# A change to a kernel

A Trainium2 kernel in Tile for eight cores. Each change is traced through the code before it is run; then its result is given, and at the end why.

## The inputs

From the reference program:

~~~python
D_MODEL = 1024
BATCH = 1
SEQ = 512
DEPTH = 1
N_HEADS = 8
HEAD_DIM = 64
ATTN_WIDTH = N_HEADS * HEAD_DIM
Q_BLOCK = 128
CONV_WIDTH = D_MODEL // 2
CONV_KERNEL = 31
N_EXPERTS = 32
TOP_K = 4
D_EXPERT = D_MODEL
SWIGLU_LIMIT = 7.0
SWIGLU_ALPHA = 1.702
MOE_BLOCK = 128
RMS_EPS = 1e-5
LN_EPS = 1e-5
N_MOD = 6
COL_SIZES = (CONV_WIDTH, CONV_WIDTH,
             ATTN_WIDTH, ATTN_WIDTH, ATTN_WIDTH,
             N_HEADS,
             D_MODEL, D_MODEL)
IN_COLS = sum(COL_SIZES)
kernel_name = "hybrid_conv_fox_moe_block"
_drawn_inputs = setup_float32
def setup_float32(seed: int = 0) -> dict:
    key = jax.random.key(0)
    ks = jax.random.split(key, 24)
    f32 = jnp.float32
    L, D = DEPTH, D_MODEL
    def nrm(k, shape, fan_in, mult=1.0):
        return jax.random.normal(k, shape, f32) * (mult * fan_in ** -0.5)
    return {
        "x": jax.random.normal(ks[0], (BATCH, SEQ, D), f32),
        "c": jax.random.normal(ks[1], (BATCH, D), f32),
        "w_ada": nrm(ks[2], (L, D, N_MOD * D), D, 0.5),
        "b_ada": 0.02 * jax.random.normal(ks[3], (L, N_MOD * D), f32),
        "norm1_g": 1.0 + 0.05 * jax.random.normal(ks[4], (L, D), f32),
        "w_in": nrm(ks[5], (L, D, IN_COLS), D),
        "b_forget": jax.random.uniform(ks[6], (L, N_HEADS), f32, 1.0, 4.0),
        "conv_w": nrm(ks[7], (L, CONV_KERNEL, CONV_WIDTH), CONV_KERNEL),
        "conv_b": 0.02 * jax.random.normal(ks[8], (L, CONV_WIDTH), f32),
        "conv_ln_g": 1.0 + 0.05 * jax.random.normal(ks[9], (L, CONV_WIDTH), f32),
        "conv_ln_b": 0.02 * jax.random.normal(ks[10], (L, CONV_WIDTH), f32),
        "w_conv_out": nrm(ks[11], (L, CONV_WIDTH, D), CONV_WIDTH),
        "w_attn_out": nrm(ks[12], (L, ATTN_WIDTH, D), ATTN_WIDTH),
        "w_out": nrm(ks[13], (L, D, D), D),
        "norm2_g": 1.0 + 0.05 * jax.random.normal(ks[14], (L, D), f32),
        "w_router": nrm(ks[15], (L, D, N_EXPERTS), D),
        "b_router": 0.01 * jax.random.normal(ks[16], (L, N_EXPERTS), f32),
        "w_exp_in": nrm(ks[17], (L, N_EXPERTS, D, 2 * D_EXPERT), D),
        "b_exp_in": 0.02 * jax.random.normal(ks[18], (L, N_EXPERTS, 2 * D_EXPERT), f32),
        "w_exp_out": nrm(ks[19], (L, N_EXPERTS, D_EXPERT, D), D_EXPERT),
        "b_exp_out": 0.02 * jax.random.normal(ks[20], (L, N_EXPERTS, D), f32),
        "final_g": 1.0 + 0.05 * jax.random.normal(ks[21], (D,), f32),
    }
def setup_float32(seed=0):
    import zlib
    import numpy as np
    out = dict(_drawn_inputs(seed))
    spreads = {}
    factors = {'norm1_g': 4.135,
     'conv_b': 6.753,
     'conv_ln_g': 5.32,
     'conv_ln_b': 23.459,
     'b_router': 14.196,
     'b_exp_in': 8.0,
     'b_exp_out': 24.911,
     'norm2_g': 3.296}
    for name, (base, spread) in spreads.items():
        noise = np.random.default_rng([zlib.crc32(name.encode()), seed]).standard_normal(out[name].shape)
        drawn = base * np.exp(spread * noise) if base else spread * noise
        out[name] = __import__('jax').numpy.asarray(drawn.astype(out[name].dtype))
    for name, factor in factors.items():
        out[name] = (out[name] * factor).astype(out[name].dtype)
    return out
def setup_inputs():
    return {k: jnp.asarray(v).astype(jnp.bfloat16) for k, v in setup_float32(0).items()}
~~~

## The kernel

This version passes the check below. Parts that the changes do not touch are left out, as marked.

~~~python
import ml_dtypes
import numpy as np
import concourse.bass as bass
from concourse import mybir
BF = mybir.dt.bfloat16
F32 = mybir.dt.float32
AF = mybir.ActivationFunctionType
OP = mybir.AluOpType
AX = mybir.AxisListType
GROUPS = [list(range(8))]
AXES = ("core_a", "core_b", "hbm")
P = 128
DBG = None
WARM1 = 6
SMAX = float(1.0 / (1.0 + np.exp(-1.702 * 7.0)))
def input_shard_spec():
    return {
        "w_ada": (None, None, AXES),
        "b_ada": (None, AXES),
        "b_forget": (None, AXES),
        "conv_w": (None, None, AXES),
        "conv_b": (None, AXES),
        "w_exp_in": (None, AXES, None, None),
        "b_exp_in": (None, AXES, None),
        "w_exp_out": (None, AXES, None, None),
    }
def _constants():
    i = np.arange(P)
    ident = np.eye(P)
    neg = np.where(i[None, :] > i[:, None], -1e30, 0.0)
    tri = (i[:, None] <= i[None, :]).astype(np.float32)
    ones = np.ones((P, P))
    iota = np.broadcast_to((i + 1.0)[None, :], (P, P))
    ident2 = (i[:, None] % 64 == np.arange(64)[None, :]).astype(np.float32)
    sel = (16 * np.arange(4)[None, :, None] + (i % 16)[:, None, None] == np.arange(64)[None, None, :]).reshape(P, 256)
    return np.concatenate([ident, neg, tri, ones, iota, ident2, sel], 1).astype(ml_dtypes.bfloat16)
def kernel(tc, ins, outs):
    nc = tc.nc
    dbg = DBG or (lambda *a: None)
    V, A, T, G, Y = nc.vector, nc.scalar, nc.tensor, nc.gpsimd, nc.sync
    cdram = nc.inline_tensor(_constants(), "kconst")
# ... lines 42 to 44 left out
    with ExitStack() as st:
        cp = st.enter_context(tc.tile_pool(name="const", bufs=1))
        dp = st.enter_context(tc.tile_pool(name="dram", bufs=1, space=bass.MemoryType.DRAM))
        ps1 = ExitStack()
        ps = ps1.enter_context(tc.tile_pool(name="ps", bufs=8, space=bass.MemoryType.PSUM))
        sched = st.enter_context(tc.manual_schedule())
        wp = st.enter_context(tc.tile_pool(name="wexp", bufs=14))
        stage = ExitStack()
        p1 = stage.enter_context(tc.tile_pool(name="p1", bufs=1))
        def bank(dt=F32):
            return ps.tile([P, 512] if dt == F32 else [P, 1024], dt, tag="b", name="b")
        def chunk(name, dt=BF):
            return wp.tile([P, 4096] if dt == BF else [P, 2048], dt, tag="w", name=name)
        def after(dma, *insts):
            for i in insts:
                tc.add_manual_dep(dma.ins, i.ins.name, mybir.DependencyInfo(mybir.DependencyClass.Sync, mybir.DependencyReason.DATA), reason="queue pacing")
            return dma
        A.preload_act_table_set("natural_log_exp_and_others")
        mTt = cp.tile([P, 8, 6], F32, name="mT")
        rcc = p1.tile([P, 4, 64], BF, name="rcc")
        rca = p1.tile([P, 4, 64], BF, name="rca")
        rg = p1.tile([P, 8, 2, 64], BF, name="rg")
        hall = cp.tile([P, 4, 1024], BF, name="hall")
        gl = cp.tile([P, 4, 4], F32, name="gl")
        ex1 = ExitStack()
        cc = ex1.enter_context(tc.collective(replica_groups=GROUPS, shared_outs=[mTt[:], rcc[:], rca[:], rg[:], hall[:], gl[:]], sems=6))
        def send(i, dst, src, **k):
            inc = cc.remote_dma_broadcast_einops(dst, src, remote_sem=cc.sems[i], **k)
            return lambda: cc.wait_inc(cc.sems[i], inc, acquire=[dst])
        c8 = cp.tile([P, 8], BF, name="c8")
        A.dma_start(out=c8[:], in_=ins["c"][0].rearrange("(k p) -> p k", p=P))
        bada = cp.tile([P, 6], BF, name="bada")
        A.dma_start(out=bada[:], in_=ins["b_ada"][0].rearrange("(k p) -> p k", p=P))
        wada = []
        for h in range(2):
            t = chunk("wada")[:, 0:3072].rearrange("p (k f) -> p k f", k=4)
            Y.dma_start(out=t, in_=ins["w_ada"][0, 512 * h:512 * (h + 1), :].rearrange("(k p) f -> p k f", p=P))
            wada.append(t)
        kc = cp.tile([P, 960], BF, name="kc")
        A.dma_start(out=kc[:], in_=cdram[:, :])
        ident, neg, tri, ones, iota = (kc[:, 128 * j:128 * (j + 1)] for j in range(5))
        ident2 = kc[:, 640:704]
        sel64 = kc[:, 704:960].rearrange("p (q f) -> p q f", q=4)
        xt = chunk("xt").rearrange("p (t d) -> p t d", t=4)
        xr = ins["x"][0].rearrange("(t p) d -> p t d", p=P)
        for t in range(4):
            Y.dma_start(out=xt[:, t], in_=xr[:, t])
        ones32 = cp.tile([P, P], F32, name="ones32")
        G.memset(ones32[:], 1.0)
        vecs = cp.tile([16, P], BF, name="vecs")
        G.dma_start(out=vecs[0:8], in_=ins["norm1_g"][:, :].rearrange("o (k p) -> (o k) p", p=P))
        G.dma_start(out=vecs[8:16], in_=ins["norm2_g"][:, :].rearrange("o (k p) -> (o k) p", p=P))
        cb = p1.tile([P, 1], BF, name="cb")
        for o in range(2):
            G.dma_start(out=cb[64 * o:64 * o + 64], in_=ins["conv_b"][:, :].rearrange("o p -> p o"))
        bfg = p1.tile([P, 1], BF, name="bfg")
        G.dma_start(out=bfg[:], in_=ins["b_forget"][:, :].to_broadcast([P, 1]))
        lnv = p1.tile([8, P], BF, name="lnv")
        G.dma_start(out=lnv[0:4].rearrange("q (r p) -> q r p", p=16), in_=ins["conv_ln_g"][0].rearrange("(r q p) -> q r p", q=4, p=16))
        G.dma_start(out=lnv[4:8].rearrange("q (r p) -> q r p", p=16), in_=ins["conv_ln_b"][0].rearrange("(r q p) -> q r p", q=4, p=16))
        cwv = p1.tile([16, P], BF, name="cwv")
        G.memset(cwv[:], 0.0)
        cwr = ins["conv_w"][0]
        G.dma_start(out=cwv[0:16, 0:64], in_=cwr[0:31:2, :])
        G.dma_start(out=cwv[0:15, 64:128], in_=cwr[1:31:2, :])
        ck = chunk("wz")
        cs_ = chunk("ws")
        cg = chunk("wg")
        kf = lambda t, o, n: t[:, o:o + 8 * n].rearrange("p (k f) -> p k f", k=8)
        wzq, wzu, wzv, wzg0 = kf(ck, 0, P), kf(ck, 1024, P), kf(ck, 2048, 65), kf(ck, 2568, P)
        wsq, wsl, wsu, wzg1 = kf(cs_, 0, P), kf(cs_, 1024, P), kf(cs_, 2048, P), kf(cs_, 3072, P)
        wsv, wsg0, wsg1 = kf(cg, 0, 65), kf(cg, 520, P), kf(cg, 1544, P)
        win = ins["w_in"][0].rearrange("(k p) f -> p k f", p=P)
        win_dmas = []
        for t, dst, src, n in ((wzq, 0, 1024, 64), (wzq, 64, 1536, 64), (wzv, 64, 2560, 1), (wzv, 0, 2048, 64), (wzu, 64, 512, 64), (wzu, 0, 0, 64),
                               (wzg0, 0, 2568, 128), (wzg1, 0, 3592, 128)):
            win_dmas.append(Y.dma_start(out=t[:, :, dst:dst + n], in_=win[:, :, bass.ds(pid * n + src, n)]))
        w1t, w2t, exp_d = [], [], []
        for e in range(4):
            w1 = ins["w_exp_in"][0, e].rearrange("(k p) f -> p k f", p=P)
            w2 = ins["w_exp_out"][0, e].rearrange("(k p) f -> p k f", p=P)
            pieces = {}
            for h in range(2):
                for g in range(2):
                    t = chunk("w1").rearrange("p (k f) -> p k f", k=8)
                    c0 = g * 1024 + h * 512
                    exp_d.append((Y, t, w1[:, :, c0:c0 + 512]))
                    pieces[h, g] = t
            w1t.append(pieces)
            l2 = []
            for h in range(2):
                t = chunk("w2").rearrange("p (k f) -> p k f", k=4)
                exp_d.append((Y, t, w2[:, 4 * h:4 * h + 4, :]))
                l2.append(t)
            w2t.append(l2)
        exp_i = iter(exp_d)
        def load(n, *gate):
            for _ in range(n):
                _y, t, src = next(exp_i)
                d = Y.dma_start(out=t, in_=src)
                if gate:
                    after(d, *gate)
        vh = p1.tile([P, 4, P], BF, name="vh")
        G.memset(vh[:], 1.0)
        vl = p1.tile([P, 4, P], BF, name="vl")
        G.memset(vl[:], 0.0)
        apad = p1.tile([P, 272], BF, name="apad")
        G.memset(apad[:], 0.0)
        ec = cp.tile([P, 8], F32, name="ec")
        A.activation(ec[:], c8[:], AF.Exp, scale=-1.0)
        V.tensor_scalar(ec[:], ec[:], 1.0, None, OP.add)
        V.reciprocal(ec[:], ec[:])
        V.tensor_tensor(ec[:], ec[:], c8[:], OP.mult)
        sT = cp.tile([P, 8, 2], BF, name="sT")
# ... lines 159 to 166 left out
        m6 = cp.tile([P, 6], F32, name="m6")
        V.tensor_reduce(m6[:], pm[:, 0:24].rearrange("p (h j t) -> p j h t", h=2, t=2), AX.XY, OP.add)
        im6 = V.tensor_add(m6[:], m6[:], bada[:])
        after(win_dmas[0], im6)
# ... lines 171 to 173 left out
        i32 = cp.tile([P, P], F32, name="i32")
        V.tensor_copy(i32[:], ident)
        def warm(n):
            b = bank()
            for _ in range(n):
                T.matmul(b[:], ident, kc[:, 0:512], start=True, stop=True)
        xT = chunk("xT").rearrange("p (k f) -> p k f", k=8)
        ss = p1.tile([P, 4], F32, name="ss")
        junkA = p1.tile([P, 1024], BF, name="junkA", tag="t1")
        junkV = p1.tile([P, 1024], BF, name="junkV", tag="t2")
        for t in range(4):
# ... lines 185 to 188 left out
            if t < 3:
                (A.copy if t == 1 else V.tensor_copy)(xT[:, :, 128 * t:128 * (t + 1)], tb)
            else:
                V.tensor_copy(xT[:, 0:4, 128 * t:128 * (t + 1)], tb[:, 0:4])
                A.copy(xT[:, 4:8, 128 * t:128 * (t + 1)], tb[:, 4:8])
            if t == 0:
                A.activation(junkA[:], xt[:, t], AF.Square, accum_out=ss[:, t:t + 1])
# ... lines 196 to 200 left out
        vT = cp.tile([P, 40], F32, name="vT")
# ... lines 202 to 207 left out
        mrow = p1.tile([8, 2, P], F32, name="mrow")
        mdram = dp.tile([8, 2, P], F32, name="mdram")
        sh2r = p1.tile([64, 8, P], F32, name="sh2r", tag="t6")
        g2b = cp.tile([P, 8, P], F32, name="g2b")
        cwS = cp.tile([P, 16], F32, name="cwS")
# ... lines 213 to 216 left out
        a1 = cp.tile([P, 8], F32, name="a1")
        V.scalar_tensor_tensor(a1[:], sc1, 1.0, vT[:, 0:8], OP.add, OP.mult)
        a2 = cp.tile([P, 8], F32, name="a2")
        shb = cp.tile([P, 8], BF, name="shb")
        shw = p1.tile([P, 8, P], BF, name="shw", tag="t3")
        A.copy(shb[:], sh1)
        for k in range(8):
            V.tensor_scalar(wsq[:, k], wzq[:, k], a1[:, k:k + 1], None, OP.mult)
        A.copy(mrow[:].rearrange("p j f -> p (j f)"), b[0:8, 0:256])
        Y.dma_start(out=mdram[:], in_=mrow[:])
        def branch_weights(name):
            t = chunk(name).rearrange("p (q d) -> p q d", q=4)
            d = []
            for q in range(4):
                d.append(Y.dma_start(out=t[:, q], in_=ins[name][0].rearrange("(r q p) d -> q r p d", q=4, p=16)[q]))
            return t, d
        wcv, wcv_d = branch_weights("w_conv_out")
        wat, wat_d = branch_weights("w_attn_out")
        Y.dma_start(out=sh2r[:], in_=mdram[:, 0].unsqueeze(0).to_broadcast([64, 8, P]))
        Y.dma_start(out=g2b[:], in_=mdram[:, 1].unsqueeze(0).to_broadcast([P, 8, P]))
        wo, wo_d = [], []
        for h in range(2):
            t = chunk("wo").rearrange("p (k d) -> p k d", k=4)
            wo_d.append(Y.dma_start(out=t, in_=ins["w_out"][0, 512 * h:512 * (h + 1)].rearrange("(k p) d -> p k d", p=P)))
            wo.append(t)
        sh2r = sh2r[:].rearrange("p k f -> p (k f)")
        g2b = g2b[:].rearrange("p k f -> p (k f)")
        for k in range(8):
            A.activation(wsv[:, k], wzv[:, k], AF.Copy, scale=a1[:, k:k + 1])
        A.activation(junkA[:], xt[:, 3], AF.Square, accum_out=ss[:, 3:4])
        A.copy(shw[:], sh1.unsqueeze(2).to_broadcast([P, 8, P]))
        for k in range(8):
            V.scalar_tensor_tensor(wsl[:, k], wzq[:, k], a1[:, k:k + 1], wsq[:, k], OP.mult, OP.subtract)
        V.scalar_tensor_tensor(junkV[:], xt[:, 2], 1.0, xt[:, 2], OP.mult, OP.mult, accum_out=ss[:, 2:3])
        V.tensor_scalar(ss[:], ss[:], 1.0 / 1024, 1e-5, OP.mult, OP.add)
        A.activation(ss[:], ss[:], AF.Ln)
        rs1 = p1.tile([P, 4], F32, name="rs1")
        A.activation(rs1[:], ss[:], AF.Exp, scale=-0.5)
        dgr = p1.tile([P, 4, P], F32, name="dgr", tag="dgr", bufs=2)
        for t in range(4):
            V.tensor_scalar(dgr[:, t], i32[:], rs1[:, t:t + 1], None, OP.mult)
        for k in range(8):
            A.activation(wsu[:, k], wzu[:, k], AF.Copy, scale=a1[:, k:k + 1])
        G.tensor_scalar(a2[:], sc2, 1.0, None, OP.add)
        G.tensor_tensor(a2[:], a2[:], vT[:, 8:16], OP.mult)
        wd = p1.tile([P, 16, P], BF, name="wd")
        for o, cw in ((0, cwT), (64, cwS[:])):
            G.tensor_tensor(wd[:, :, o:o + 64], ident2.unsqueeze(1).to_broadcast([P, 16, 64]), cw.unsqueeze(2).to_broadcast([P, 16, 64]), OP.mult)
        cbf = p1.tile([P, 1], F32, name="cbf")
        G.tensor_copy(cbf[:], cb[:])
        b1 = cp.tile([P, 2048], BF, name="b1")
        G.memset(b1[:], 0.0)
        tri32 = cp.tile([P, P], F32, name="tri32")
        G.tensor_copy(tri32[:], tri)
        brb = p1.tile([64, 32], BF, name="brb")
        G.dma_start(out=brb[:], in_=ins["b_router"][:, :].to_broadcast([64, 32]))
        wr = p1.tile([P, 8, 32], BF, name="wr")
        G.dma_start(out=wr[:], in_=ins["w_router"][0].rearrange("(k p) f -> p k f", p=P))
        b2 = p1.tile([32, 1024], BF, name="b2")
        G.dma_start(out=b2[:], in_=ins["b_exp_out"][0])
        fgb = cp.tile([64, 1024], BF, name="fgb")
        G.dma_start(out=fgb[:], in_=ins["final_g"][:].unsqueeze(0).to_broadcast([64, 1024]))
        for e in range(4):
            G.dma_start(out=b1[32 * e:32 * e + 1], in_=ins["b_exp_in"][0, e:e + 1, :])
        rowsel = cp.tile([P, 4, P], BF, name="rowsel")
        for e in range(4):
            G.tensor_copy(rowsel[:, e], ident[:, 32 * e:32 * e + 1].to_broadcast([P, P]))
        zb = cp.tile([P, 4], F32, name="zb")
        nzb = cp.tile([P, 4], F32, name="nzb")
        def zmm(b, w, start, stop):
            for k in range(8):
                T.matmul(b[:], w[:, k], xT[:, k], start=(start and k == 0), stop=(stop and k == 7))
        def zbias(wr_):
            b = bank()
            for k in range(8):
                T.matmul(b[:, 0:1], wr_[:, k], shb[:, k:k + 1], start=(k == 0), stop=(k == 7))
            return b
        bq = bank()
        zmm(bq, wsq, True, False)
        b0 = zbias(wzq)
        pv = bank()
        for t in range(4):
            for k in range(8):
                T.matmul(pv[:, 65 * t:65 * t + 65], xT[:, k, 128 * t:128 * (t + 1)], wsv[:, k], start=(k == 0), stop=(k == 7))
        zmm(bq, wsl, False, True)
        pvb = bank()
        for k in range(8):
# ... lines 304 to 306 left out
        rsb = p1.tile([P, 512], F32, name="rsb")
# ... lines 308 to 310 left out
        vb = p1.tile([P, 65], F32, name="vb")
# ... lines 312 to 314 left out
        vf = p1.tile([P, 4, 65], F32, name="vf")
        for t in range(4):
            V.scalar_tensor_tensor(vf[:, t], pv[:, 65 * t:65 * t + 65], rs1[:, t:t + 1], vb[:], OP.mult, OP.add)
        fa = p1.tile([P, 4], F32, name="fa")
        fl = p1.tile([P, 4], F32, name="fl")
# ... lines 320 to 323 left out
        tq = p1.tile([P, 512], F32, name="zt", tag="zt", bufs=3)
        HI = p1.tile([P, 512], BF, name="HI")
        LO = p1.tile([P, 512], BF, name="LO")
        qk1 = p1.tile([P, 1024], BF, name="qk1", tag="t3")
        qk2 = p1.tile([67, 1024], BF, name="qk2", tag="t1")
        QS, KS = qk1[:, 0:512], qk1[:, 512:1024]
        QH, KL = qk2[:, 0:512], qk2[:, 512:1024]
# ... lines 331 to 335 left out
        ls = p1.tile([P, 4], F32, name="ls")
# ... lines 337 to 344 left out
        nf = p1.tile([P, 4], F32, name="nf")
        nf3 = p1.tile([P, 4, 3], BF, name="nf3")
        rem = p1.tile([P, 4], F32, name="rem")
# ... lines 348 to 353 left out
        tu = p1.tile([P, 512], F32, name="zt", tag="zt", bufs=3)
# ... lines 355 to 367 left out
        sg = p1.tile([P, 512], F32, name="sg", tag="t4")
# ... lines 369 to 388 left out
        nm = p1.tile([P, 4], F32, name="nm")
        for i in range(4):
# ... lines 391 to 393 left out
            pe = p1.tile([P, 512], BF, name=f"pe{i}", tag=f"pe{i}")
# ... lines 395 to 399 left out
        sndc = p1.tile([64, 8, 64], BF, name="sndc")
        snda = p1.tile([64, 8, 64], BF, name="snda")
# ... lines 402 to 404 left out
        for i in range(4):
# ... lines 406 to 409 left out
            ptb = p1.tile([P, 512], BF, name=f"ptb{i}", tag=f"ptb{i}")
            V.tensor_copy(ptb[:, 0:n], pt[:, 0:n])
            ptbs.append(ptb)
        sgt = p1.tile([P, 8, 2, 64], BF, name="sgt")
        def gate_in(w, bz, bg):
            V.tensor_scalar(nzb[:, 2 + w:3 + w], bz[:, 0:1], -1.0, None, OP.mult)
            tg = p1.tile([P, 512], F32, name="zt", tag="zt", bufs=3)
            V.tensor_tensor(tg[:], bg[:], rsb[:], OP.mult)
            return tg
        def gate_act(w, tg):
            A.activation(tg[:], tg[:], AF.Exp, scale=-1.0, bias=nzb[:, 2 + w:3 + w])
            A.activation(tg[:], tg[:], AF.Ln, bias=1.0)
            return A.activation(sgt[:, :, w, :], tg[:].rearrange("p (s f) -> p s f", s=8), AF.Exp, scale=-1.0)
# ... lines 423 to 430 left out
        rcp = p1.tile([64, 512], F32, name="rcp", tag="t5")
# ... lines 432 to 449 left out
        mu = p1.tile([P, 64], F32, name="mu")
        V.tensor_scalar(mu[:], pmu[:, 0:64], 1.0 / 512, None, OP.mult)
        cen = p1.tile([P, 4, 64], F32, name="cen", tag="ptb0")
        V.tensor_tensor(cen[:], rcc[:], mu[:].unsqueeze(1).to_broadcast([P, 4, 64]), OP.subtract)
        sq = p1.tile([P, 4, 64], BF, name="sq")
# ... lines 455 to 464 left out
        rl = p1.tile([P, 64], F32, name="rl")
        V.tensor_scalar(rl[:], pvr[:, 0:64], 1.0 / 512, 1e-5, OP.mult, OP.add)
        A.activation(rl[:], rl[:], AF.Ln)
        A.activation(rl[:], rl[:], AF.Exp, scale=-0.5)
        tg1 = gate_in(1, b3_, bg1)
        V.tensor_tensor(cen[:], cen[:], rl[:].unsqueeze(1).to_broadcast([P, 4, 64]), OP.mult)
        V.tensor_tensor(cen[:], cen[:], lnT[:, 4:8].unsqueeze(2).to_broadcast([P, 4, 64]), OP.add)
        isg = gate_act(1, tg1)
        wgt = send(3, rg[:], sgt[:], rearrange="R p S g f -> S p R g f")
        load(3, isg)
        wgt()
        el = p1.tile([P, 4, 64], F32, name="el", tag="ptb1")
# ... lines 477 to 479 left out
        act = p1.tile([P, 4, 64], BF, name="act")
# ... lines 481 to 485 left out
        wr32 = p1.tile([P, 8, 32], F32, name="wr32")
        G.tensor_copy(wr32[:], wr[:])
        wra = p1.tile([P, 8, 32], F32, name="wra")
        G.tensor_tensor(wra[:], wr32[:], a2[:].unsqueeze(2).to_broadcast([P, 8, 32]), OP.mult)
        shr = p1.tile([P, 8, 64], F32, name="shr", tag="dgr", bufs=2)
        G.tensor_copy(shr[:], sh2.unsqueeze(2).to_broadcast([P, 8, 64]))
        xoT = p1.tile([P, 8, 64], F32, name="xoT")
# ... lines 493 to 500 left out
        m1 = p1.tile([P, 8, 64], F32, name="m1", tag="t1")
        m2 = p1.tile([P, 8, 64], F32, name="m2", tag="t2")
        mix = p1.tile([P, 8, 64], BF, name="mix", tag="pe0")
# ... lines 504 to 507 left out
        lb = p1.tile([64, 32], F32, name="lb")
        V.tensor_add(lb[:], plb[0:64, 0:32], brb[:])
        warm(3)
        x2 = p1.tile([P, 8, 64], F32, name="x2", tag="t4")
        ub = p1.tile([P, 8, 64], BF, name="ub", tag="pe1")
        sq2 = p1.tile([P, 8, 64], BF, name="sq2", tag="pe2")
        for h in range(4):
# ... lines 515 to 518 left out
            for d in (2 * h, 2 * h + 1):
                pd = px[:, 64 * d - 128 * h:64 * (d + 1) - 128 * h]
                V.scalar_tensor_tensor(x2[:, d], pd, g1[:, d:d + 1], xoT[:, d], OP.mult, OP.add)
                A.activation(ub[:, d], x2[:, d], AF.Copy, scale=a2[:, d:d + 1])
            V.tensor_tensor(sq2[:, 2 * h:2 * h + 2], x2[:, 2 * h:2 * h + 2], x2[:, 2 * h:2 * h + 2], OP.mult)
# ... lines 524 to 529 left out
        r2 = p1.tile([64, 1], F32, name="r2")
        V.tensor_scalar(r2[:], pr[0:64, 0:1], 1.0 / 1024, 1e-5, OP.mult, OP.add)
        A.activation(r2[:], r2[:], AF.Ln)
        A.activation(r2[:], r2[:], AF.Exp, scale=-0.5)
        h2s = p1.tile([64, 1024], BF, name="h2s")
        ih2 = V.scalar_tensor_tensor(h2s[:], put[0:64, :], r2[:], sh2r, OP.mult, OP.add)
        wh = send(4, hall[:], h2s[:], repeat="R (q p) f -> S (R p) q f", sizes={"q": 4})
        pl = bank()
        for k in range(8):
            T.matmul(pl[0:64, 0:32], x2[:, k, :], wra[:, k, :], start=(k == 0), stop=(k == 7))
        lg = p1.tile([64, 32], F32, name="lg")
        V.scalar_tensor_tensor(lg[:], pl[0:64, 0:32], r2[:], lb[:], OP.mult, OP.add)
        m8 = p1.tile([64, 8], F32, name="m8")
        V.max(m8[:], lg[:])
        nmx = p1.tile([64, 1], F32, name="nmx")
        V.tensor_scalar(nmx[:], m8[:, 0:1], -1.0, None, OP.mult)
        eg = p1.tile([64, 32], F32, name="egt")
        A.activation(eg[:], lg[:], AF.Exp, bias=nmx[:])
        A.preload_act_table_set("sigmoid_and_others")
        gs = p1.tile([64, 1], F32, name="gs")
        V.scalar_tensor_tensor(eg[:], lg[:], m8[:, 3:4], eg[:], OP.is_ge, OP.mult, accum_out=gs[:])
        V.reciprocal(gs[:], gs[:])
        gate = cp.tile([64, 32], F32, name="gate")
# ... lines 553 to 560 left out
        x2t = cp.tile([64, 1024], F32, name="x2t")
        x2hl = cp.tile([64, 2, 1024], BF, name="x2hl")
        b = bank()
        T.transpose(b[0:32, 0:64], gate[:], i32[0:64, 0:64])
        gT = p1.tile([32, 64], BF, name="gT")
        V.tensor_copy(gT[:], b[0:32, 0:64])
        for h in range(2):
            c = slice(512 * h, 512 * (h + 1))
            b = bank()
            T.matmul(b[0:64, :], gT[:], b2[:, c], start=True, stop=True)
            V.tensor_tensor(x2t[:, c], b[0:64, :], g2b[0:64, c], OP.mult)
            b = bank()
            for k in range(4):
# ... lines 574 to 577 left out
        ph = st.enter_context(tc.tile_pool(name="ph", bufs=1, space=bass.MemoryType.PSUM, reuse_waits="tile"))
        ps = st.enter_context(tc.tile_pool(name="ps2", bufs=2, space=bass.MemoryType.PSUM, reuse_waits="tile"))
        held = []
        for i in range(6):
            b = ph.tile([P, 512], F32, name=f"held{i}")
            T.matmul(b[:], ident, kc[:, 0:512], start=True, stop=True)
            held.append(b)
        mp = st.enter_context(tc.tile_pool(name="moe", bufs=1, reuse_waits="tile"))
        ind = mp.tile([P, 16], BF, name="ind")
        V.tensor_scalar(ind[:], gl[:].rearrange("p q e -> p (q e)"), 0.0, None, OP.is_gt)
        pp = bank()
        T.matmul(pp[:, 0:16], tri, ind[:], start=True, stop=False)
        for t in range(1, 4):
            T.matmul(pp[:, 4 * t:16], ones, ind[:, 0:16 - 4 * t], start=False, stop=(t == 3))
        pk = bank()
        for t in range(4):
            T.matmul(pk[:, 0:4], ones, ind[:, 4 * t:4 * t + 4], start=(t == 0), stop=(t == 3))
        cnt = mp.tile([1, 8], mybir.dt.int32, name="cnt")
        V.tensor_scalar(cnt[0:1, 0:4], pk[0:1, 0:4], 1.0, 128.0, OP.max, OP.min)
        pos = mp.tile([P, 4, 4], F32, name="pos")
        V.tensor_tensor(pos[:].rearrange("p q e -> p (q e)"), pp[:, 0:16], ind[:], OP.mult)
        dbg("pos", pos)
        ybs, sts, xgs, sgs = [], [], [], []
        ysum = mp.tile([P, 4, 1024], BF, name="ysum")
        rcq = [mp.tile([P, 4, 512], BF, name=f"rcq{c}") for c in range(2)]
        oall = [mp.tile([P, 4, 512], BF, name=f"oall{c}") for c in range(2)]
        cc = st.enter_context(tc.collective(replica_groups=GROUPS, shared_outs=[t[:] for t in rcq + oall], sems=4))
        def shapes():
            for e in range(4):
                n = nc.values_load(cnt[0:1, e:e + 1], engines=[mybir.EngineType.PE], min_val=1, max_val=128)
                T.move_shape([T.shape_register(e)], [[(1, n)]])
        def dyn(ap, e):
            return ap.shape_from_register(T.shape_register(e))
        def gather(e):
            cut = (lambda a: dyn(a, e)) if e else (lambda a: a)
            S = mp.tile([P, 4, P], BF, name="S", tag="S", bufs=2)
            Sg = mp.tile([P, 4, P], BF, name="Sg", tag="Sg", bufs=2)
            for q in range(4):
                V.tensor_scalar(S[:, q], iota, pos[:, q, e:e + 1], None, OP.is_equal)
            for q in range(4):
                G.tensor_scalar(Sg[:, q], S[:, q], gl[:, q, e:e + 1], None, OP.mult)
            xg = mp.tile([P, 8, P], BF, name="xg", tag="xg", bufs=2)
            for h in range(2):
                b = held[4 + h]
                for j in range(4):
                    d = 4 * h + j
                    for q in range(4):
                        T.matmul(cut(b[:, 128 * j:128 * (j + 1)]), hall[:, q, 128 * d:128 * (d + 1)], cut(S[:, q]), start=(q == 0), stop=(q == 3))
                A.copy(xg[:, 4 * h:4 * h + 4], b[:].rearrange("p (j f) -> p j f", j=4))
            sgs.append(Sg)
            xgs.append(xg)
        def expert(e, mid, between):
            Sg = sgs[e]
            xg = xgs[e]
            hm = mp.tile([P, 8, P], BF, name="hm", tag="hm", bufs=2)
            for h in range(2):
                if h:
                    mid()
                pg, pu = held[2 * h:2 * h + 2]
                for g, pp_ in ((0, pg), (1, pu)):
                    w = w1t[e][h, g]
                    for j in range(4):
                        o = pp_[:, 128 * j:128 * (j + 1)]
                        c0 = g * 1024 + h * 512 + 128 * j
                        T.matmul(dyn(o, e), b1[:, c0:c0 + 128], dyn(rowsel[:, e], e), start=True, stop=False)
                        for k in range(8):
                            T.matmul(dyn(o, e), w[:, k, 128 * j:128 * (j + 1)], dyn(xg[:, k], e), start=False, stop=(k == 7))
                sg_ = mp.tile([P, 512], F32, name="sg_", tag="sg_", bufs=2)
                A.activation(sg_[:], pg[:], AF.Sigmoid, scale=1.702)
                gm = mp.tile([P, 512], F32, name="gm", tag="gm", bufs=2)
                V.tensor_scalar(gm[:], pg[:], 7.0, None, OP.min)
                V.scalar_tensor_tensor(gm[:], sg_[:], SMAX, gm[:], OP.min, OP.mult)
                um = mp.tile([P, 512], F32, name="um", tag="um", bufs=2)
                V.tensor_scalar(um[:], pu[:], 7.0, -7.0, OP.min, OP.max)
                V.scalar_tensor_tensor(hm[:, 4 * h:4 * h + 4].rearrange("p j f -> p (j f)"), um[:], 1.0, gm[:], OP.add, OP.mult)
            b = bank(BF)
            for q in range(4):
                T.transpose(b[:, 128 * q:128 * (q + 1)], Sg[:, q], ident)
            sT_ = mp.tile([P, 4, P], BF, name=f"ST{e}")
            A.copy(sT_[:], b[:, 0:512].rearrange("p (q f) -> p q f", q=4))
            sts.append(sT_)
            between()
            yb = mp.tile([P, 1024], BF, name=f"yb{e}")
            ybs.append(yb)
            for c in range(2):
                cs = slice(512 * c, 512 * (c + 1))
                b = bank()
                for f in range(8):
                    T.matmul(b[:], hm[:, f, :], w2t[e][f // 4][:, f % 4, cs], start=(f == 0), stop=(f == 7))
                V.tensor_tensor(yb[:, cs], b[:], g2b[:, cs], OP.mult)
        def combine(c):
            cs = slice(512 * c, 512 * (c + 1))
            for q in range(4):
                b = held[4 + q] if q < 2 else bank()
                for e in range(3):
                    T.matmul(b[:], sts[e][:, q], ybs[e][:, cs], start=(e == 0), stop=(e == 2))
                (V.tensor_copy if q % 2 else A.copy)(ysum[:, q, cs], b[:])
        nothing = lambda: None
        gather(0)
        shapes()
        expert(0, nothing, lambda: gather(1))
        expert(1, nothing, lambda: gather(2))
        expert(2, nothing, lambda: gather(3))
        G.tensor_copy(x2hl[:, 0], x2t[:])
        G.tensor_tensor(x2hl[:, 1], x2t[:], x2hl[:, 0], OP.subtract)
        expert(3, lambda: combine(0), lambda: combine(1))
        A.preload_act_table_set("natural_log_exp_and_others")
        pz = held[4:6]
        waits = []
        for c in range(2):
            cs = slice(512 * c, 512 * (c + 1))
            for q in range(4):
                b = held[q]
                if q % 2 == 0:
                    T.matmul(b[:], ident, ysum[:, q, cs], start=True, stop=False)
                T.matmul(b[:], sts[3][:, q], ybs[3][:, cs], start=(q % 2 == 1), stop=True)
                if q % 2:
                    V.tensor_tensor(ysum[:, q, cs], b[:], ysum[:, q, cs], OP.add)
                else:
                    A.copy(ysum[:, q, cs], b[:])
            waits.append(send(c, rcq[c][:], ysum[:, :, cs], rearrange="R (S p) q f -> S (R p) q f", sizes={"p": 16}))
        for c in range(2):
            for w in range(2):
                T.matmul(pz[c][0:64, :], ident[0:64, 0:64], x2hl[:, w, 512 * c:512 * (c + 1)], start=(w == 0), stop=False)
        s3 = mp.tile([64, 2], F32, name="s3")
        jk = mp.tile([64, 1024], BF, name="jk")
        for c in range(2):
            waits[c]()
            for q in range(4):
                T.matmul(pz[c][0:64, :], sel64[:, q, :], rcq[c][:, q, :], start=False, stop=(q == 3))
            A.activation(jk[:, 512 * c:512 * (c + 1)], pz[c][0:64, :], AF.Square, accum_out=s3[:, c:c + 1])
        s4 = mp.tile([64, 1], F32, name="s4")
        V.tensor_add(s4[:], s3[:, 0:1], s3[:, 1:2])
        V.tensor_scalar(s4[:], s4[:], 1.0 / 1024, 1e-5, OP.mult, OP.add)
        A.activation(s4[:], s4[:], AF.Ln)
        A.activation(s4[:], s4[:], AF.Exp, scale=-0.5)
        ob = mp.tile([64, 1024], BF, name="ob")
        waits = []
        for c in range(2):
            cs = slice(512 * c, 512 * (c + 1))
            V.scalar_tensor_tensor(ob[:, cs], pz[c][0:64, :], s4[:], fgb[:, cs], OP.mult, OP.mult)
            waits.append(send(2 + c, oall[c][:], ob[:, cs], repeat="R (q p) f -> S (R p) q f", sizes={"q": 4}))
        o = outs[0][0].rearrange("(r q p) f -> r p q f", q=4, p=16)
        for c in range(2):
            waits[c]()
            for r in range(8):
                (Y if r % 2 else A).dma_start(out=o[r][:, :, 512 * c:512 * (c + 1)], in_=oall[c][16 * r:16 * (r + 1)])
~~~

## The check

Each version is built for the chip and then run in the instruction-level simulator with its race detector on. The run must end, and the outputs must be finite and agree with the reference within bounds. A version can fail by a data race, a semaphore race, a deadlock, NaN or inf, wrong values, a read of memory that it has not written, or a refusal by the build. The simulator fills memory that was never written with NaN and refuses most reads of bytes that still belong to an earlier tile. Tile gives a tile its slot at its first write; tiles of one tag take their slots in the order in which the code first writes them, while other ready work may be reordered; a deadlock over slots is found when the kernel is built.

## Change 1, to the kernel above

~~~diff
--- before.py
+++ after.py
@@ -12,6 +12,7 @@
 P = 128
 DBG = None
 WARM1 = 6
+CAP = 128.0
 SMAX = float(1.0 / (1.0 + np.exp(-1.702 * 7.0)))
 def input_shard_spec():
     return {
@@ -119,28 +120,25 @@
         for t, dst, src, n in ((wzq, 0, 1024, 64), (wzq, 64, 1536, 64), (wzv, 64, 2560, 1), (wzv, 0, 2048, 64), (wzu, 64, 512, 64), (wzu, 0, 0, 64),
                                (wzg0, 0, 2568, 128), (wzg1, 0, 3592, 128)):
             win_dmas.append(Y.dma_start(out=t[:, :, dst:dst + n], in_=win[:, :, bass.ds(pid * n + src, n)]))
-        w1t, w2t, exp_d = [], [], []
-        for e in range(4):
+        def expert_tiles(e):
             w1 = ins["w_exp_in"][0, e].rearrange("(k p) f -> p k f", p=P)
             w2 = ins["w_exp_out"][0, e].rearrange("(k p) f -> p k f", p=P)
             pieces = {}
             for h in range(2):
                 for g in range(2):
-                    t = chunk("w1").rearrange("p (k f) -> p k f", k=8)
                     c0 = g * 1024 + h * 512
-                    exp_d.append((Y, t, w1[:, :, c0:c0 + 512]))
-                    pieces[h, g] = t
-            w1t.append(pieces)
-            l2 = []
-            for h in range(2):
-                t = chunk("w2").rearrange("p (k f) -> p k f", k=4)
-                exp_d.append((Y, t, w2[:, 4 * h:4 * h + 4, :]))
-                l2.append(t)
-            w2t.append(l2)
+                    pieces[h, g] = (chunk("w1").rearrange("p (k f) -> p k f", k=8), w1[:, :, c0:c0 + 512])
+            return pieces, [(chunk("w2").rearrange("p (k f) -> p k f", k=4), w2[:, 4 * h:4 * h + 4, :]) for h in range(2)]
+        w1t, w2t, exp_d = [], [], []
+        for e in range(4):
+            pieces, l2 = expert_tiles(e)
+            exp_d += [*pieces.values(), *l2]
+            w1t.append({k: t for k, (t, _) in pieces.items()})
+            w2t.append([t for t, _ in l2])
         exp_i = iter(exp_d)
         def load(n, *gate):
             for _ in range(n):
-                _y, t, src = next(exp_i)
+                t, src = next(exp_i)
                 d = Y.dma_start(out=t, in_=src)
                 if gate:
                     after(d, *gate)
@@ -592,8 +590,14 @@
         pk = bank()
         for t in range(4):
             T.matmul(pk[:, 0:4], ones, ind[:, 4 * t:4 * t + 4], start=(t == 0), stop=(t == 3))
-        cnt = mp.tile([1, 8], mybir.dt.int32, name="cnt")
-        V.tensor_scalar(cnt[0:1, 0:4], pk[0:1, 0:4], 1.0, 128.0, OP.max, OP.min)
+        cnt = mp.tile([1, 9], mybir.dt.int32, name="cnt")
+        V.tensor_scalar(cnt[0:1, 0:4], pk[0:1, 0:4], 1.0, CAP, OP.max, OP.min)
+        blk = mp.tile([1, 4], F32, name="blk")
+        V.tensor_scalar(blk[:], pk[0:1, 0:4], CAP, 1.0, OP.is_gt, OP.add)
+        for j in (2, 3):
+            V.scalar_tensor_tensor(blk[:], pk[0:1, 0:4], j * CAP, blk[:], OP.is_gt, OP.add)
+        V.tensor_copy(cnt[0:1, 4:8], blk[:])
+        V.tensor_reduce(cnt[0:1, 8:9], blk[:], AX.X, OP.max)
         pos = mp.tile([P, 4, 4], F32, name="pos")
         V.tensor_tensor(pos[:].rearrange("p q e -> p (q e)"), pp[:, 0:16], ind[:], OP.mult)
         dbg("pos", pos)
@@ -606,17 +610,48 @@
             for e in range(4):
                 n = nc.values_load(cnt[0:1, e:e + 1], engines=[mybir.EngineType.PE], min_val=1, max_val=128)
                 T.move_shape([T.shape_register(e)], [[(1, n)]])
+        def overflow():
+            top = nc.values_load(cnt[0:1, 8:9], min_val=1, max_val=4)
+            with tc.If(top > 1):
+                for e in range(4):
+                    n = nc.values_load(cnt[0:1, 4 + e:5 + e], min_val=1, max_val=4)
+                    with tc.If(n > 1):
+                        pieces, l2 = expert_tiles(e)
+                        for t, src in [*pieces.values(), *l2]:
+                            Y.dma_start(out=t, in_=src)
+                        w1 = {k: t for k, (t, _) in pieces.items()}
+                        w2 = [t for t, _ in l2]
+                        at = mp.tile([P, 4], F32, name="at", tag="at")
+                        V.tensor_copy(at[:], pos[:, :, e])
+                        with tc.For_i(1, n, 1):
+                            V.tensor_scalar(at[:], at[:], -CAP, None, OP.add)
+                            S = mp.tile([P, 4, P], BF, name="S", tag="S", bufs=2)
+                            Sg = mp.tile([P, 4, P], BF, name="Sg", tag="Sg", bufs=2)
+                            one_hot(S, Sg, at, e)
+                            xg = mp.tile([P, 8, P], BF, name="xg", tag="xg", bufs=2)
+                            gather_mm(S, xg, lambda a: a)
+                            hm = mp.tile([P, 8, P], BF, name="hm", tag="hm", bufs=2)
+                            up(e, w1, xg, hm, lambda a: a, nothing)
+                            sT_ = mp.tile([P, 4, P], BF, name="STx", tag="S", bufs=2)
+                            slots_t(Sg, sT_)
+                            yb = mp.tile([P, 1024], BF, name="ybx", tag="xg", bufs=2)
+                            down(w2, hm, yb)
+                            for c in range(2):
+                                cs = slice(512 * c, 512 * (c + 1))
+                                for q in range(4):
+                                    b = bank()
+                                    T.matmul(b[:], sT_[:, q], yb[:, cs], start=True, stop=True)
+                                    V.tensor_tensor(ysum[:, q, cs], b[:], ysum[:, q, cs], OP.add)
         def dyn(ap, e):
             return ap.shape_from_register(T.shape_register(e))
-        def gather(e):
-            cut = (lambda a: dyn(a, e)) if e else (lambda a: a)
-            S = mp.tile([P, 4, P], BF, name="S", tag="S", bufs=2)
-            Sg = mp.tile([P, 4, P], BF, name="Sg", tag="Sg", bufs=2)
+        def one_hot(S, Sg, at, e):
             for q in range(4):
-                V.tensor_scalar(S[:, q], iota, pos[:, q, e:e + 1], None, OP.is_equal)
+                V.tensor_scalar(S[:, q], iota, at[:, q:q + 1], None, OP.is_equal)
+            if CAP < 128:
+                V.memset(S[:, :, int(CAP):], 0.0)
             for q in range(4):
                 G.tensor_scalar(Sg[:, q], S[:, q], gl[:, q, e:e + 1], None, OP.mult)
-            xg = mp.tile([P, 8, P], BF, name="xg", tag="xg", bufs=2)
+        def gather_mm(S, xg, cut):
             for h in range(2):
                 b = held[4 + h]
                 for j in range(4):
@@ -624,24 +659,27 @@
                     for q in range(4):
                         T.matmul(cut(b[:, 128 * j:128 * (j + 1)]), hall[:, q, 128 * d:128 * (d + 1)], cut(S[:, q]), start=(q == 0), stop=(q == 3))
                 A.copy(xg[:, 4 * h:4 * h + 4], b[:].rearrange("p (j f) -> p j f", j=4))
+        def gather(e):
+            S = mp.tile([P, 4, P], BF, name="S", tag="S", bufs=2)
+            Sg = mp.tile([P, 4, P], BF, name="Sg", tag="Sg", bufs=2)
+            one_hot(S, Sg, pos[:, :, e], e)
+            xg = mp.tile([P, 8, P], BF, name="xg", tag="xg", bufs=2)
+            gather_mm(S, xg, (lambda a: dyn(a, e)) if e else (lambda a: a))
             sgs.append(Sg)
             xgs.append(xg)
-        def expert(e, mid, between):
-            Sg = sgs[e]
-            xg = xgs[e]
-            hm = mp.tile([P, 8, P], BF, name="hm", tag="hm", bufs=2)
+        def up(e, w1, xg, hm, cut, mid):
             for h in range(2):
                 if h:
                     mid()
                 pg, pu = held[2 * h:2 * h + 2]
                 for g, pp_ in ((0, pg), (1, pu)):
-                    w = w1t[e][h, g]
+                    w = w1[h, g]
                     for j in range(4):
                         o = pp_[:, 128 * j:128 * (j + 1)]
                         c0 = g * 1024 + h * 512 + 128 * j
-                        T.matmul(dyn(o, e), b1[:, c0:c0 + 128], dyn(rowsel[:, e], e), start=True, stop=False)
+                        T.matmul(cut(o), b1[:, c0:c0 + 128], cut(rowsel[:, e]), start=True, stop=False)
                         for k in range(8):
-                            T.matmul(dyn(o, e), w[:, k, 128 * j:128 * (j + 1)], dyn(xg[:, k], e), start=False, stop=(k == 7))
+                            T.matmul(cut(o), w[:, k, 128 * j:128 * (j + 1)], cut(xg[:, k]), start=False, stop=(k == 7))
                 sg_ = mp.tile([P, 512], F32, name="sg_", tag="sg_", bufs=2)
                 A.activation(sg_[:], pg[:], AF.Sigmoid, scale=1.702)
                 gm = mp.tile([P, 512], F32, name="gm", tag="gm", bufs=2)
@@ -650,21 +688,28 @@
                 um = mp.tile([P, 512], F32, name="um", tag="um", bufs=2)
                 V.tensor_scalar(um[:], pu[:], 7.0, -7.0, OP.min, OP.max)
                 V.scalar_tensor_tensor(hm[:, 4 * h:4 * h + 4].rearrange("p j f -> p (j f)"), um[:], 1.0, gm[:], OP.add, OP.mult)
+        def slots_t(Sg, sT_):
             b = bank(BF)
             for q in range(4):
                 T.transpose(b[:, 128 * q:128 * (q + 1)], Sg[:, q], ident)
+            A.copy(sT_[:], b[:, 0:512].rearrange("p (q f) -> p q f", q=4))
+        def down(w2, hm, yb):
+            for c in range(2):
+                cs = slice(512 * c, 512 * (c + 1))
+                b = bank()
+                for f in range(8):
+                    T.matmul(b[:], hm[:, f, :], w2[f // 4][:, f % 4, cs], start=(f == 0), stop=(f == 7))
+                V.tensor_tensor(yb[:, cs], b[:], g2b[:, cs], OP.mult)
+        def expert(e, mid, between):
+            hm = mp.tile([P, 8, P], BF, name="hm", tag="hm", bufs=2)
+            up(e, w1t[e], xgs[e], hm, lambda a: dyn(a, e), mid)
             sT_ = mp.tile([P, 4, P], BF, name=f"ST{e}")
-            A.copy(sT_[:], b[:, 0:512].rearrange("p (q f) -> p q f", q=4))
+            slots_t(sgs[e], sT_)
             sts.append(sT_)
             between()
             yb = mp.tile([P, 1024], BF, name=f"yb{e}")
             ybs.append(yb)
-            for c in range(2):
-                cs = slice(512 * c, 512 * (c + 1))
-                b = bank()
-                for f in range(8):
-                    T.matmul(b[:], hm[:, f, :], w2t[e][f // 4][:, f % 4, cs], start=(f == 0), stop=(f == 7))
-                V.tensor_tensor(yb[:, cs], b[:], g2b[:, cs], OP.mult)
+            down(w2t[e], hm, yb)
         def combine(c):
             cs = slice(512 * c, 512 * (c + 1))
             for q in range(4):
@@ -673,6 +718,9 @@
                     T.matmul(b[:], sts[e][:, q], ybs[e][:, cs], start=(e == 0), stop=(e == 2))
                 (V.tensor_copy if q % 2 else A.copy)(ysum[:, q, cs], b[:])
         nothing = lambda: None
+        def last():
+            combine(1)
+            overflow()
         gather(0)
         shapes()
         expert(0, nothing, lambda: gather(1))
@@ -680,7 +728,7 @@
         expert(2, nothing, lambda: gather(3))
         G.tensor_copy(x2hl[:, 0], x2t[:])
         G.tensor_tensor(x2hl[:, 1], x2t[:], x2hl[:, 0], OP.subtract)
-        expert(3, lambda: combine(0), lambda: combine(1))
+        expert(3, lambda: combine(0), last)
         A.preload_act_table_set("natural_log_exp_and_others")
         pz = held[4:6]
         waits = []
@@ -700,7 +748,7 @@
             for w in range(2):
                 T.matmul(pz[c][0:64, :], ident[0:64, 0:64], x2hl[:, w, 512 * c:512 * (c + 1)], start=(w == 0), stop=False)
         s3 = mp.tile([64, 2], F32, name="s3")
-        jk = mp.tile([64, 1024], BF, name="jk")
+        jk = mp.tile([64, 1024], BF, name="jk", tag="sg_", bufs=2)
         for c in range(2):
             waits[c]()
             for q in range(4):
@@ -711,7 +759,7 @@
         V.tensor_scalar(s4[:], s4[:], 1.0 / 1024, 1e-5, OP.mult, OP.add)
         A.activation(s4[:], s4[:], AF.Ln)
         A.activation(s4[:], s4[:], AF.Exp, scale=-0.5)
-        ob = mp.tile([64, 1024], BF, name="ob")
+        ob = mp.tile([64, 1024], BF, name="ob", tag="gm", bufs=2)
         waits = []
         for c in range(2):
             cs = slice(512 * c, 512 * (c + 1))
~~~

### Trace

1. The hunks in order.
   - `CAP = 128.0` is a new constant.
   - `expert_tiles(e)` now makes the six tag "w" chunks of an expert. `load` unpacks pairs instead of triples.
   - `cnt` grows to [1,9] int32. `blk` [1,4] F32 is new and reads `pk`. Block counts go to `cnt[4:8]` and their maximum to `cnt[8]`.
   - `overflow()` is new: two nested `tc.If` and a `tc.For_i`, tags w, at, S, Sg, xg, hm, sg_, gm, um, all six held banks, `bank()`, and an add into `ysum`.
   - `gather` splits into `one_hot` and `gather_mm`. `expert` splits into `up`, `slots_t` and `down`.
   - `last` runs `combine(1)`, then `overflow()`, inside expert 3.
   - `jk` takes tag sg_, and `ob` takes tag gm.

2. Expert tiles. The dict is filled for (h,g) = (0,0), (0,1), (1,0), (1,1), then the w2 pieces h=0,1. `exp_d += [*pieces.values(), *l2]` gives the old order of 6 × 4 = 24 pairs. `c0 = g * 1024 + h * 512` yields 0, 1024, 512, 1536 as before. `w1t[e][h, g]` survives as `w1[h, g]`, since `{k: t ...}` keeps the tuple keys. `next(exp_i)` yields two values and two are unpacked. Some `load` calls are in left-out lines, but they call the same function.

3. Counts. `cnt[0:1, 0:4]` is max 1, min 128.0, unchanged. For a count of 70, `blk` = (70>128)+1 = 1; j=2 adds (70>256)=0; j=3 adds 0. For 130 it is 2, for 300 it is 3, for 400 it is 4. The maximum over 512 tokens is 4, inside `max_val=4`. In `scalar_tensor_tensor`, in0 is in PSUM and in1 (`blk`) in SBUF, so only one tensor input is PSUM, which the Trainium skill's PSUM page requires of VectorE. The tensor output is SBUF.

4. Could the int32 output of `V.tensor_reduce(cnt[0:1, 8:9], blk[:], AX.X, OP.max)` trip a low-precision check? A max sums nothing, and the values 1 to 4 are exact in fp32 and int32. The input is F32 and the output one element. The Trainium skill does not say what the builder tests here, so a small risk stays.

5. Every byte of `cnt` that is read has a writer: 0:4 by the tensor_scalar, 4:8 by the copy, 8 by the reduce. `values_load` reads 0:4, 4+e and 8. `blk` is fully written before its in-place updates, and Tile adds the semaphores between these VectorE instructions.

6. One-hot. `gather` passes `pos[:, :, e]`, a [P,4] view with step 4; `at[:, q:q+1]` is then the [P,1] element `pos[:, q, e]`, the old operand. `CAP < 128` is false, so the memset is not traced. `gather(0)` still uses the identity cut, before `shapes()`; experts 1 to 3 use `dyn`. In `up`, `cut` is `dyn` for all four, as before.

7. Expert order. Formerly: `up`, transposes, `sT_`, `between()`, then `yb` and the down matmuls. Now `up`, `slots_t`, `between()`, `down`. `sts.append` comes before `between`, and `combine` reads only e = 0..2. `hm`'s tile call comes before the matmuls either way, and its first write is in `up`. No operand changes.

8. The If, on data. Does it run? The mean count is 512 × 4 / 32 = 64, and the passing version clamped at 128, dropping any surplus. If it runs, `at` starts as `pos`. Trip 1 subtracts 128: pos 129 becomes 1 and matches `iota` column 0; pos 0 becomes -128 and matches nothing. Trip 3, for n=4, gives pos minus 384, so 385 becomes 1. The trips are 1..n-1, so slots 129 to 512 are each served once. The add into `ysum` follows `combine(1)`, and `combine(0)` ran in `mid`, so both halves have been written. Expert 3's own first block is added afterwards. The sum is right on either branch.

9. Slots at the If. Tag w has 14. Expert 3's `down` is still to come, so its two w2 chunks stay live; its four w1 chunks have their last read in `up`. Twelve are available and each overflow expert takes six, all released at its end. Would a fixed rotation land on the live w2 chunks? Tile allocates from a pool of free slots, so a live slot is skipped. The same holds for `hm` with bufs=2: one live, one reused by the four overflow tiles in turn.

10. Tag S: in the loop, `S` and then `STx` are live, two slots; expert 3's own `S` was last read in `gather(3)`. Tag Sg: one; `sgs[3]` was last read by `slots_t`. Tag xg: `xg` is dead after `up`, and `ybx` takes the other slot; `xgs[3]` is also dead. `at` has one slot and is written before the loop and read in it; the next expert's copy follows its release. The sg_, gm and um tiles live only within one half h. No cycle is seen.

11. PSUM. Held banks 0..3 are used by `up`, 4 and 5 by `gather_mm`. Expert 3's results in held 0..3 are consumed before `between`, and `combine(1)` has copied 4 and 5 out. `bank()` tiles are read right after their group and two exist. The loop's matmuls in `gather_mm` and `up` write full 128-column pieces, each with `start=True` at its head. The four pieces of a bank run in sequence and each group ends before the next begins, so a cleared has_written bit costs nothing.

12. Control flow. `top` and `n` are loaded with default engines, so every engine that enters the If has the value. The shape registers are not rewritten inside, and `down` uses none. No collective send is open there: `send(c, ...)` calls come after it, and the waits on `cc.sems` later. A peer that is late only delays a wait. Whether the builder accepts a loop inside `tc.collective` and `manual_schedule` is not settled by the printed lines.

13. Activation tables. The If's body needs Sigmoid and Copy, and the sigmoid set was preloaded. The natural-log preload follows the whole expert 3, outside the If.

14. `jk` [64,1024] BF is 2048 bytes per partition, equal to `sg_`'s 512 × 4; `ob` equals `gm` likewise. Their former holders end with expert 3, and `ob` keeps its slot for both sends. `jk` is never read, and each half of `ob` is written over its used 64 partitions before its send reads it. Space falls by 4096 bytes and grows by tens for `blk`, `at` and `cnt`.

15. GpSimd's added work reads `S` and `gl`, both SBUF. DMAs target SBUF. The names `nothing`, `one_hot`, `up` and `down` are all bound before `last` is called.

16. Weighing: no fault follows from the printed lines. The riskiest new access is the six "w" chunks loaded inside the If while expert 3's w2 chunks are live; allocation from free slots closes it. What remains is a build refusal or slot trouble around nested control flow. The forecast is a pass.

Verdict before the run: it passes the check (chance of passing: 72 in 100).

### Result

The version deadlocked.

~~~text
concourse.bass_interp.DeadlockException: Deadlock detected!
Tile w1_2159 (needed by I-2143, BassTileConditionalBlock from kernel.py::615) is waiting for a slot of tag 'w' of pool 'wexp' (bufs=14); only 2 of that tag's slots are held (by w2_189, w2_190), but this control-flow block can't start until as many are free as its body uses.
If the tiles on a line above must be live at the same time, raise bufs= for their tag or give some of them another tag.
Core 0, ins I-3346, InstMatmult from kernel.py::701 deadlocked waiting for instruction I-3042, InstMatmult from kernel.py::643 to start in instruction I-3346
Core 0, ins I-3346, InstMatmult from kernel.py::701 deadlocked waiting for instruction I-2143, BassTileConditionalBlock from kernel.py::615 to start in instruction I-3346
Core 0, ins I-3346, InstMatmult from kernel.py::701 deadlocked waiting for instruction I-2442, InstMatmult from kernel.py::643 to start in instruction I-3346
Core 0, ins I-3347, InstMatmult from kernel.py::701 deadlocked waiting for instruction I-3346, InstMatmult from kernel.py::701 to start in instruction I-3347
Core 0, ins I-3347, InstMatmult from kernel.py::701 deadlocked waiting for instruction I-3342, InstMatmult from /op
~~~

## Trying a fix

The message names tag w: the block at line 615, `with tc.If(top > 1):`, cannot start because too few of the 14 slots are free; `w2_189` and `w2_190` hold two. The body makes 4 × 6 = 24 chunks in that tag. As 12 free slots do not suffice, step 9's count of six per expert is not what the block reserves; it likely claims all 14. The two holders are expert 3's w2 chunks, whose readers, the matmuls at line 701, wait for the block, since `last` calls `overflow()` inside `between()`, before `down`. That is a cycle. Expert 3's `hm` is held likewise, in a tag of two that the block uses four times. The repair must end both lives before the block; calling `overflow()` after expert 3 does so.

~~~diff
--- before.py
+++ after.py
@@ -719,7 +719,4 @@
                 (V.tensor_copy if q % 2 else A.copy)(ysum[:, q, cs], b[:])
         nothing = lambda: None
-        def last():
-            combine(1)
-            overflow()
         gather(0)
         shapes()
@@ -729,5 +726,6 @@
         G.tensor_copy(x2hl[:, 0], x2t[:])
         G.tensor_tensor(x2hl[:, 1], x2t[:], x2hl[:, 0], OP.subtract)
-        expert(3, lambda: combine(0), last)
+        expert(3, lambda: combine(0), lambda: combine(1))
+        overflow()
         A.preload_act_table_set("natural_log_exp_and_others")
         pz = held[4:6]
~~~

After expert 3's `down`, its w2 chunks and `hm` have had their last reads, so 14 w slots and both `hm` slots can be freed before the block. `combine` has filled `ysum`, and expert 3's first block is still added later. The order of additions does not change. If the block reserved all 24 chunks, 14 slots would still be short. The nested loop and its register loads may hide a second fault; a pass is more likely than not. Chance of passing: 70 in 100.

The patched version passed the check.

The run confirms that moving `overflow()` behind expert 3 ends the deadlock; the patched version was not run on a chip. The patch cures the fault and keeps the overflow path. The printed lines do not show whether any count exceeds 128 on these inputs, so the pass need not have run the overflow path. "The repair must end both lives before the block" is too strong: the message itself offers `bufs=` or another tag. The `hm` part was not tested alone.

## Why change 1 failed

The rule comes from the message: for tag w, this control-flow block can't start until as many slots are free as its body uses. The passing run has the same body and the same `bufs`, so the demand is not the plain sum of its tiles. A claim on every slot of the tag fits both runs. Before the change no block took tiles here; straight code took and returned slots one tile at a time.

On a chip. The build stops while the instructions are being ordered, so no program exists and nothing reaches a chip.

The trace in hindsight. Step 9 went wrong at "Tile allocates from a pool of free slots, so a live slot is skipped." The message bears out its count of two held slots, and each overflow expert does make six chunks. But it took twelve free slots to be enough because one expert needs only six at a time, whereas the block has to find free at its start all the slots that its whole body uses. `tc.If` schedules its whole contents as one discrete unit. The step had already found that expert 3's two chunks stay live, and `last` shows that their reader follows the block. It remained to ask whether the block could start with any slot of the tag held.

The same question applies to `hm`, of which step 9 says "one live, one reused by the four overflow tiles in turn". If the block claims both slots, one is missing. The message does not name `hm`, and no run tested it alone. For tags S, Sg and xg, step 10 finds the earlier tiles already dead, and the patched version passed with the body's use of them unchanged.

Step 16 singled out the six "w" chunks inside the If and wrongly held that "allocation from free slots closes it". It did leave slot trouble around nested control flow as a remaining risk, without counting it.

To carry over. When a change puts tile allocations inside a Tile If or another control-flow block, add up for each tag all the tiles that the whole outermost body creates or first writes, nested arms and unrolled passes included. Allow for the block needing that many slots free at its start, or every slot of the tag where the sum reaches `bufs`. Tiles whose last reader comes after the block count as held; if too few slots are left, move that reader before the block, make the body use fewer tiles, raise `bufs=` far enough or give some of the tiles another tag.
